# A change to a kernel

A Trainium2 kernel in raw Bass. Each change is traced through the code before it is run; then its result is given, and at the end why.

## The inputs

From the reference program:

~~~python
D_MODEL = 1024
BATCH = 1
SEQ = 512
DEPTH = 1
GRID_W = 64
CTX_LEN = 256
MIX_WIDTH = D_MODEL
POOL_WIDTH = MIX_WIDTH // 2
N_POOL_GROUPS = 4
POOL_GROUP_DIM = POOL_WIDTH // N_POOL_GROUPS
POOL_WINDOWS = (2, 4, 8, 16)
ATTN_WIDTH = MIX_WIDTH - POOL_WIDTH
N_HEADS = 8
HEAD_DIM = ATTN_WIDTH // N_HEADS
NA_KH = 8
NA_KW = 16
NA_QB = 16
NA_KB = 32
NA_NCB = GRID_W // NA_QB
D_FF = 4 * D_MODEL
N_MOD = 6
EPS = 1e-6
N_MEM = 256
MLA_HEADS = 4
QK_NOPE = 128
QK_ROPE = 64
QK_HEAD = QK_NOPE + QK_ROPE
V_HEAD = 128
Q_LORA = 384
KV_LORA = 256
ROPE_THETA = 10000.0
Q_BLOCK = 128
HG_HEADS = 4
HG_DK = 128
HG_DV = 128
HG_CHUNK = 64
MEM_HEADS = 4
MEM_HEAD_DIM = 128
MLA_WIDTH = MLA_HEADS * V_HEAD
HG_KWIDTH = HG_HEADS * HG_DK
HG_WIDTH = HG_HEADS * HG_DV
MEM_WIDTH = MEM_HEADS * MEM_HEAD_DIM
MIX_WIDTH_2 = MLA_WIDTH + HG_WIDTH + MEM_WIDTH
D_FF_2 = -(-8 * D_MODEL // (3 * 256)) * 256
IN_WIDTH = Q_LORA + KV_LORA + QK_ROPE + 2 * HG_KWIDTH + 2 * HG_WIDTH + MEM_WIDTH
def setup_inputs(seed=0):
    out = dict(first_inputs(seed))
    for name, value in second_inputs(seed + 1).items():
        if name != "x":
            out[name + "_2"] = value
    return out
def setup_inputs(seed=0):
    import zlib
    import numpy as np
    out = dict(_drawn_inputs(seed))
    spreads = {}
    factors = {'rpb': 8.0,
     'q_a_norm_2': 3.98,
     'mla_q_norm_2': 4.108,
     'mla_k_norm_2': 4.073,
     'hg_lb_logits_2': 8.0,
     'hg_out_norm_2': 4.307,
     'mem_q_norm_2': 3.57,
     'mla_out_norm_2': 3.622,
     'mem_out_norm_2': 3.83,
     'norm_ffn_2': 2.766}
    for name, (base, spread) in spreads.items():
        noise = np.random.default_rng([zlib.crc32(name.encode()), seed]).standard_normal(out[name].shape)
        drawn = base * np.exp(spread * noise) if base else spread * noise
        out[name] = __import__('jax').numpy.asarray(drawn.astype(out[name].dtype))
    for name, factor in factors.items():
        out[name] = (out[name] * factor).astype(out[name].dtype)
    return out
~~~

## The kernel

This version passes the check below. Parts that the changes do not touch are left out, as marked.

~~~python
import itertools
from collections import namedtuple
import numpy as np
import concourse.bass as bass
from concourse import mybir
F32 = mybir.dt.float32
F32R = mybir.dt.float32r
U8 = mybir.dt.uint8
I32 = mybir.dt.int32
ALU = mybir.AluOpType
ACT = mybir.ActivationFunctionType
AX = mybir.AxisListType.X
# ... lines 13 to 16 left out
NROW = 4
CB = 8
# ... lines 19 to 21 left out
    at = 0
# ... lines 23 to 31 left out
O_ID, O_PERM, O_NA, O_CAUSAL, O_INVF, NCST = 0, 128, 256, 1024, 1152, 1153
WIDE = {"w_in": (12, 16), "w_mem_kv_2": (4, 8), "w_in_2": (14, 18), "w_ukv_2": (4, 8)}
HALF = {"w_mlp_out": 16, "w_down_2": 11, "w_out_2": 4}
def plan_weights():
    plan = []
    def tile(name, m, ks, raw=False):
        plan.extend((name, k, m, raw) for k in ks)
    def wide(name, m0, ks):
# ... lines 40 to 48 stand in the diff
    group([("w_in", m) for m in range(6)], range(8))
    for m in range(6, 12):
        tile("w_in", m, range(8))
    wide("w_in", 12, range(8))
    group([("w_out", m) for m in range(4)], range(8))
# ... lines 54 to 57 left out
    for half in range(2):
# ... lines 59 to 80 left out
    for half in range(2):
# ... lines 82 to 94 left out
def _wide(name, m):
    lo, hi = WIDE.get(name, (0, 0))
    return lo <= m < hi
def _tables():
    place, split, count, final = {}, {}, [], {}
    for at, b in enumerate(PLAN):
# ... lines 101 to 106 left out
    for at, b in enumerate(PLAN):
# ... lines 108 to 114 left out
PLACE, SPLIT, COUNT, RAISED = _tables()
SPLIT_AT = list(SPLIT)
FIRST, PAIRS = 8, 24
ROW_PLACE = [p % NROW if p < 20 else 2 + p % 2 for p in range(PAIRS)]
def row_turn(p):
    return ROW_PLACE[:p + 1].count(ROW_PLACE[p])
# ... lines 121 to 133 left out
        self.engine, self.met = engine, {}
    def wait_ge(self, sem, value):
        if value > self.met.get(sem.name, 0):
            self.engine.wait_ge(sem, value)
            self.met[sem.name] = value
SIGNALS = (
# ... lines 140 to 154 left out
    "lat qp qp_sq qp_g kg k_sq kg_g rope_mm rope qn qn_sq q_n kn kn_sq k_n col col_sb vl_mm vl_a vl_v "
    "mix2_hi mix2 part x2_s x2 ga silu_g gm gu x_out"
).split()
Signals = namedtuple("Signals", SIGNALS)
def before(**stages):
# ... lines 160 to 172 stand in the diff
def rooted(name):
    return 2 * ROOTS.index(name) + 2
def logged(name):
    return 2 * ROOTS.index(name) + 1
def summed(name):
    return SUMMED.index(name) + 1
# ... lines 179 to 194 left out
KS = (0, 64, 192, 256)
def _banks():
    of, n = {}, 0
# ... lines 198 to 208 left out
    for half in range(2):
# ... lines 210 to 220 left out
    for half in range(2):
# ... lines 222 to 225 left out
BANK = _banks()
def build(nc, xt, xn, ctxt, memt, pos, wall, vec, cst, invc, hmask, rpbw, poolw, out):
# ... lines 228 to 230 left out
    row_in = (s.rows0, s.rows1, s.rows2, s.rows3)
    K = 1024
    base = 16512
    def at(name, offset, shape, dt=F32):
        return nc.alloc_sbuf_tensor_at(name, shape, dt, offset=base + offset)
    xT = at("xT", 0, [128, 8, 512])
    hH = at("hH", 16 * K, [128, 8, 512], F32R)
    hL = at("hL", 32 * K, [128, 8, 512], F32R)
# ... lines 239 to 241 left out
    tm = [at("tmp", (88 + 2 * i) * K, [128, 512]) for i in range(4)]
    rs = [at("rs", (96 + 2 * i) * K, [128, 512]) for i in range(2)]
    acc = [at("acc", (100 + 2 * i) * K, [128, 512]) for i in range(2)]
    t0 = 104 * K
    cs = at("cst", t0, [128, NCST])
    vecs = at("vecs", t0 + 4672, [128, NVEC])
    ones = at("ones", t0 + 5312, [128, 128])
    mod = at("mod", t0 + 5824, [128, 48, 2])
    coef = at("coef", t0 + 6208, [128, 5, 8])
# ... lines 251 to 253 left out
    R = t0 + 6656
# ... lines 255 to 258 left out
    hcH = at("hcH", R, [128, 8, 256], F32R)
    hcL = at("hcL", R + 8 * K, [128, 8, 256], F32R)
    vE = at("vE", R + 16 * K, [128, 4, 512])
    xc = vE[:, :, :].rearrange("p a (b t) -> p (a b) t", t=256)
    qT = at("qT", R + 24 * K, [128, 4, 512])
    kT = at("kT", R + 32 * K, [128, 4, 512])
    kcT = at("kcT", R + 40 * K, [128, 4, 256])
    vO = at("vO", R + 44 * K, [128, 3, 512])
    vC = at("vC", R + 50 * K, [128, 2, 512])
    up = at("up", R + 54 * K, [128, 4, 528])
    Q = R + 54 * K + 8448
    xq = at("xq", Q, [128, 8, 512])
# ... lines 271 to 277 stand in the diff
    bra = [at("bra", Q + 2880 * i, [128, 720]) for i in range(2)]
    bms = [at("bms", Q + 5760 + 3 * K * i, [128, 3, 256]) for i in range(2)]
    P1 = [at("P", Q + 11904 + 2 * K * i, [128, 512]) for i in range(3)]
    PT1 = [at("PTs", Q + 18048 + 2 * K * i, [128, 512]) for i in range(2)]
    kvM = at("kvM", R, [128, 4, 512])
# ... lines 283 to 292 left out
    Z = R + 30 * K
# ... lines 294 to 296 left out
    hm = at("hm", Z + 32 * K, [128, 8, 128], U8)
# ... lines 298 to 325 left out
    bank = [nc.alloc_psum_tensor(f"bank{i}", [128, 512], F32)[:, :] for i in range(8)]
    STAT = bank[7]
# ... lines 328 to 330 left out
    def vcs(name):
        p, n = VEC[name]
        return vecs[:, p:p + n]
    def view(ap, off, dims):
        return bass.AP(ap.tensor, ap.offset + off, [list(ap.ap[0])] + dims)
    ident = cs[:, O_ID:O_ID + 128]
    perm = cs[:, O_PERM:O_PERM + 128]
    cc = vcs("cc")
# ... lines 339 to 344 left out
    def turns():
        n = 0
        while True:
# ... lines 348 to 354 stand in the diff
        pe = Queue(nc.tensor)
        matmul, transpose = nc.tensor.matmul, nc.tensor.transpose
        freed = [None] * 8
        def claim(b):
            if freed[b]:
                pe.wait_ge(*freed[b])
            return bank[b]
        def weights(name, k, m, width=1):
# ... lines 363 to 365 left out
            lo, hi = p % CB * 128, (p % CB + width) * 128
# ... lines 367 to 371 left out
        def tile(name, m, ks, outs, part=None):
            for n, k in enumerate(ks):
# ... lines 374 to 376 left out
                for o, x in outs:
                    x_h, x_l, sem, value = x(k)
                    pe.wait_ge(sem, value)
                    mm = products(o, w_h, w_l, x_h, x_l, n == 0, n == len(ks) - 1)
                if raise_:
                    mm.then_inc(s.product, 1)
        def group(tiles, ks, x, outs, beside=None):
            for n, k in enumerate(ks):
                x_h, x_l, sem, value = x(k)
                pe.wait_ge(sem, value)
                for (name, m), o in zip(tiles, outs):
                    w_h, w_l, raise_ = weights(name, k, m)
                    mm = products(o, w_h, w_l, x_h, x_l, n == 0, n == len(ks) - 1)
                    if raise_:
                        mm.then_inc(s.product, 1)
                    if beside is not None:
                        beside(k, m)
        def rows(name, m0, ks, tokens, outs, beside=None):
            for n, k in enumerate(ks):
                w_h, w_l, raise_ = weights(name, k, m0, 4)
                for x, o in zip(tokens, outs):
                    x_h, x_l, sem, value = x(k)
                    pe.wait_ge(sem, value)
                    matmul(o, x_h, w_h, start=n == 0, stop=False)
                    matmul(o, x_h, w_l, start=False, stop=False)
                    mm = matmul(o, x_l, w_h, start=False, stop=n == len(ks) - 1)
                if raise_:
                    mm.then_inc(s.product, 1)
                if beside is not None:
                    beside(k)
        def statistic(name, parts, n=512):
            o = claim(7)
            for i, (sq, lo, hi) in enumerate(parts):
                mm = matmul(o[:, 0:n], ones[lo:hi, :], sq, start=i == 0, stop=i == len(parts) - 1)
            mm.then_inc(s.summed, 1)
            freed[7] = s.root, logged(name)
        def scores(a, i, parts):
            o = claim(a.sc(i))
            for lhsT, rhs, c0, c1, first, last in parts:
                mm = matmul(o[:, c0:c1], lhsT, rhs, start=first, stop=last)
            mm.then_inc(s.scores, 1)
            freed[a.sc(i)] = s.expd, a.base + i + 1
        def turn(a, i):
            o = claim(a.pt(i))
            pe.wait_ge(s.scaled, a.base + i + 1)
            for c in range(0, a.w(i), 128):
                mm = transpose(o[:, c:c + 128], a.P[i % 3][:, c:c + 128], ident)
            mm.then_inc(s.turned, 1)
            freed[a.pt(i)] = s.turned_sb, a.base + i + 1
        def weigh(a, i, o, values):
            pe.wait_ge(s.turned_sb, a.base + i + 1)
# ... lines 428 to 452 stand in the diff
            for j in range(8):
                mm = matmul(o[:, j:j + 1], macc[sec % 2][:, 128 * j:128 * j + 128], ones[:, 0:1], start=True, stop=True)
# ... lines 455 to 485 stand in the diff
            if m >= 6:
                tile("w_in", m, range(8), [(claim(BANK["w_in", m]), X1)])
            freed[BANK["w_in", m]] = s.q, m - 3
        for m in range(8, 12):
            b, b2, b3 = BANK["w_in", m], BANK["ctx", m], BANK["pool", m - 8]
            tile("w_in", m, range(8), [(claim(b), X1), (claim(b2)[:, 0:256], XC)])
# ... lines 492 to 498 left out
            freed[b3] = s.pool_y, g + 1
        late_columns(2)
# ... lines 501 to 510 stand in the diff
            pe.wait_ge(s.q, h // 2 + 1)
            pe.wait_ge(s.k, 2 * (h // 2) + 2)
            q_ = qT[r0:r0 + 64, h // 2, 128 * nb:128 * nb + 128]
            scores(near, i, [(q_, kT[r0:r0 + 64, h // 2, ks:ks + 256], 0, 256, True, True),
                             (q_, kcT[r0:r0 + 64, h // 2, :], 256, 512, True, True)])
        def near_values(i):
            h, nb = divmod(i, 4)
            r0, ks, b = 64 * (h % 2), KS[nb], near.o(i)
            if i % 8 == 0:
# ... lines 520 to 534 stand in the diff
            if 0 <= i - 3 < near.n:
                near_values(i - 3)
            if i in (4, 9):
                late_columns(3 if i == 4 else 4)
        def MX(k):
            return hH[:, k, :], hL[:, k, :], s.mix, MIXED[k]
        group([("w_out", m) for m in range(4)], range(8), MX, [claim(BANK["w_out", m]) for m in range(4)])
        for m in range(4):
            freed[BANK["w_out", m]] = s.y_sq, m + 1
        for m in range(4, 8):
# ... lines 545 to 548 left out
            if m == 5:
                pe.wait_ge(s.add_v, ADD_V.m + 7)
# ... lines 551 to 561 left out
        outs = [claim(BANK["mem_v", i]) for i in range(2)]
# ... lines 563 to 567 left out
        freed[7] = s.root, logged("pre_mlp")
# ... lines 569 to 572 left out
        for half in range(2):
# ... lines 574 to 596 left out
        group(fs, range(8), X3, [claim(BANK[t]) for t in fs])
# ... lines 598 to 827 left out
        for half in range(2):
# ... lines 829 to 848 left out
    def scalar_program():
# ... lines 850 to 852 left out
        held = [None] * 4
        def ahead(name, k, m, chunks=NHL):
            nonlocal split_n
            while split_n < reach(name, k, m, chunks):
                i = split_n
                c = SPLIT_AT[i]
                n = sum(b is not None for b in PLAN[c * CB:c * CB + CB]) * 128
                act.wait_ge(raw_in[i % NRAW], 16 * (i // NRAW + 1))
                if i >= NHL:
                    act.wait_ge(s.product, chunk_done(i - NHL))
                activation(wH[i % NHL][:, 0:n], raw[i % NRAW][:, 0:n], ACT.Copy).then_inc(s.w_hi, 1)
                split_n += 1
        def room(t):
            if held[t]:
                act.wait_ge(*held[t])
        def copy(dst, src, sem, scale=None):
            if scale is None:
                activation(dst, src, ACT.Copy).then_inc(sem, 1)
            else:
                activation(dst, src, ACT.Copy, scale=scale).then_inc(sem, 1)
        def root(name, features, dst, n=512, from_=None):
            if from_ is None:
                act.wait_ge(s.summed, summed(name))
            else:
                act.wait_ge(*from_)
            activation(dst[:, 0:n], STAT[:, 0:n], ACT.Ln, bias=eps[:, 0:1], scale=1.0 / features).then_inc(s.root, 1)
            act.wait_ge(s.root, logged(name))
            activation(dst[:, 0:n], dst[:, 0:n], ACT.Exp, scale=-0.5).then_inc(s.root, 1)
        def square(dst, src, sem):
            activation(dst, src, ACT.Square).then_inc(sem, 1)
        def exponent(a, i):
            g, w = a.base + i, a.w(i)
            act.wait_ge(s.top, g + 1)
            act.wait_ge(s.turned, max(a.base, g - 2))
            activation(a.P[i % 3][:, 0:w], bank[a.sc(i)][:, 0:w], ACT.Exp, bias=small[i % 6][:, 0:1], scale=a.scale,
                       accum_out=small[i % 6][:, 1:2]).then_inc(s.expd, 1)
        def turned(a, i):
            g, w = a.base + i, a.w(i)
            act.wait_ge(s.turned, g + 1)
            act.wait_ge(s.weighed, max(a.base, g - 1))
# ... lines 893 to 942 stand in the diff
                ahead("w_in", 7, m)
            act.wait_ge(s.product, done("w_in", 7, m))
            if m < 4:
                activation(up[:, m, 8:520].rearrange("p (r c) -> p c r", c=64),
                           bank[BANK["w_in", m]].rearrange("p (c r) -> p c r", r=8), ACT.Copy).then_inc(s.u, 1)
            elif m < 8:
                copy(qT[:, m - 4, :], bank[BANK["w_in", m]], s.q, 0.125)
            else:
                copy(kT[:, m - 8, :], bank[BANK["w_in", m]], s.k)
                copy(kcT[:, m - 8, :], bank[BANK["ctx", m]][:, 0:256], s.k)
# ... lines 953 to 977 stand in the diff
            n = i // 8
            act.wait_ge(s.weighed, i + 1)
            act.wait_ge(s.mix, max(0, MIXED[4 + n - 1]) if n else 0)
            activation(tm[0][:, :].rearrange("p (r c) -> p c r", c=64),
# ... lines 982 to 990 stand in the diff
            if 0 <= i - 3 < near.n:
                near_out(i - 3)
            if i % 4 == 1 and i < 16:
                g = i // 4
                act.wait_ge(s.pool_y, g + 1)
                copy(hH[:, g, :], up[:, g, 0:512], s.hi)
            if i in (10, 18, 26):
                ahead("w_out", (i - 10) // 4, 0, 1)
        def mixer_tile(m):
# ... lines 1000 to 1003 left out
            if m == 0:
                act.wait_ge(s.summed, summed("x"))
# ... lines 1006 to 1071 left out
        for half in range(2):
# ... lines 1073 to 1372 left out
        for half in range(2):
# ... lines 1374 to 1387 left out
    def vector_program():
        dve = Queue(nc.vector)
        tt, ts, stt = nc.vector.tensor_tensor, nc.vector.tensor_scalar, nc.vector.scalar_tensor_tensor
        late_n = 0
        def rest(low, src, high, sem):
            tt(low, src, high.bitcast(F32), ALU.subtract).then_inc(sem, 1)
        def late_rows(n):
            nonlocal late_n
            for _ in range(n):
                (sec, k), pair = divmod(late_n, 8), FIRST + late_n // 2
                place = ROW_PLACE[pair]
# ... lines 1399 to 1402 left out
                if k == 0:
                    dve.wait_ge(s.mod_sum, max(0, sec - 1))
                    ts(sums, w, ck, None, ALU.mult).then_inc(s.mod_acc, 1)
                else:
                    dve.wait_ge(s.mod_acc, late_n)
                    stt(out=sums, in0=w, scalar=ck, in1=sums, op0=ALU.mult, op1=ALU.add).then_inc(s.mod_acc, 1)
                late_n += 1
        def late_vector(sec):
            dve.wait_ge(s.mod_sum, sec - 1)
            tt(mod[:, 8 * sec:8 * sec + 8, 0], STAT[:, 0:8], vcs("b_mod")[:, 8 * sec:8 * sec + 8],
               ALU.add).then_inc(s.mod_late, 1)
        def top(a, i):
            g, w = a.base + i, a.w(i)
            b, sm = bank[a.sc(i)], small[i % 6]
            nc.vector.tensor_reduce(sm[:, 0:1], b[:, 0:w], AX, ALU.max, negate=True).then_inc(
                s.biased if a.scale != 1.0 else s.top, 1)
        def normalize(a, i):
# ... lines 1420 to 1422 left out
            dve.wait_ge(s.recip, g + 1)
            ts(a.P[i % 3][:, 0:w], a.P[i % 3][:, 0:w], sm[:, 2:3], None, ALU.mult).then_inc(s.scaled, 1)
# ... lines 1425 to 1480 stand in the diff
            src, length, step, i = up[:, g, :], 528, 1, 0
            dve.wait_ge(s.u, g + 1)
            dve.wait_ge(s.pad, 2)
            while step < w:
                o = pa[i % 2][:, 0:length - step]
                dve.wait_ge(s.pooled, n)
                tt(o, src[:, 0:length - step], src[:, step:length], ALU.add).then_inc(s.pooled, 1)
                src, length, step, i, n = pa[i % 2], length - step, 2 * step, i + 1, n + 1
            lo = w // 2
            dve.wait_ge(s.pooled, n)
            dve.wait_ge(s.pool_in, 32)
# ... lines 1492 to 1518 stand in the diff
        window(2)
        late_rows(4)
        window(3)
# ... lines 1522 to 1541 stand in the diff
                late_vector(3 if i == 6 else 4)
        late_rows(8)
        dve.wait_ge(s.mod_late, 3)
        tt(coef[:, 2, :], mod[:, 16:24, 0], vcs("g_post_mix"), ALU.mult).then_inc(s.coef_b, 1)
        stt(out=coef[:, 3, :], in0=mod[:, 32:40, 0], scalar=1.0, in1=vcs("g_pre_mlp"), op0=ALU.add,
            op1=ALU.mult).then_inc(s.coef_b, 1)
        for j in range(1, 8):
            dve.wait_ge(s.m_sq, j + 1)
            if j > 1:
                dve.wait_ge(s.add_v, ADD_V.m + j - 1)
            tt(acc[1][:, 0:256], acc[1][:, 0:256], tm[2 + j % 2][:, 0:256], ALU.add).then_inc(s.add_v, 1)
        late_vector(5)
        dve.wait_ge(s.root, rooted("mem"))
        dve.wait_ge(s.mix, 8)
        for j in range(9):
            if j < 8:
                if j >= 2:
                    dve.wait_ge(s.rest_g if j % 2 else s.rest_v, REST.hm + j // 2)
                stt(out=tm[j % 2][:, 0:256], in0=xm[:, j, :], scalar=vc("norm_mem_2", j), in1=rs[0][:, 0:256],
                    op0=ALU.mult, op1=ALU.mult).then_inc(s.full, 1)
# ... lines 1562 to 1618 left out
        for half in range(2):
# ... lines 1620 to 1907 left out
        for half in range(2):
# ... lines 1909 to 1922 left out
            for m in range(8):
                dve.wait_ge(s.product, done("w_down_2", 11 * half + 10, m))
                tt(xT[:, m, :], xT[:, m, :], bank[BANK["w_down_2", 8 * half + m]], ALU.add).then_inc(s.x_out, 1)
    def gpsimd_program():
        pool = Queue(nc.gpsimd)
        tt = nc.gpsimd.tensor_tensor
        split_n = 0
        def ahead(name, k, m, chunks=NHL):
            nonlocal split_n
            while split_n < reach(name, k, m, chunks):
                i = split_n
                c = SPLIT_AT[i]
                n = sum(b is not None for b in PLAN[c * CB:c * CB + CB]) * 128
                pool.wait_ge(s.w_hi, i + 1)
                tt(wL[i % NHL][:, 0:n], raw[i % NRAW][:, 0:n], wH[i % NHL][:, 0:n].bitcast(F32),
                   ALU.subtract).then_inc(s.w_lo, 1)
                split_n += 1
        def rest(low, src, high, sem):
            tt(low, src, high.bitcast(F32), ALU.subtract).then_inc(sem, 1)
# ... lines 1942 to 1977 stand in the diff
            pool.wait_ge(bias_in[h % 2], 16 * (h // 2 + 1))
            pool.wait_ge(s.cst_in, 16)
            if h >= 2:
                pool.wait_ge(s.biased, 4 * (h - 1))
            for n, j0 in enumerate((16, 8, 0)):
                src = bra[h % 2][:, :].rearrange("p (j f) -> p j f", f=15)[:, 16 - j0:48 - j0, 0:8][:, ::-1, ::-1]
                tt(bms[h % 2][:, n, :].rearrange("p (j f) -> p j f", f=8), src,
                   cs[:, O_NA + 256 * n:O_NA + 256 * n + 256].rearrange("p (j f) -> p j f", f=8),
                   ALU.add).then_inc(s.bias, 1)
# ... lines 1987 to 1990 left out
        for i in range(near.n + 3):
            if i % 8 == 2 and i > 2:
                n = i // 8 - 1
                pool.wait_ge(s.hi, HI.mix + MIXED[4 + n])
# ... lines 1995 to 2023 left out
        for half in range(2):
# ... lines 2025 to 2153 left out
        for half in range(2):
# ... lines 2155 to 2165 left out
    def sync_program():
        sp = Queue(nc.sync)
        def bias_load(h):
            if h >= 2:
                sp.wait_ge(s.bias, 3 * (h - 1))
            nc.sync.dma_start(bra[h % 2][:, :], rpbw[h]).then_inc(bias_in[h % 2], 16)
        def rows_load(*pairs):
# ... lines 2173 to 2179 stand in the diff
                                  ).then_inc(row_in[ROW_PLACE[p]], 16)
        def weights_load(i):
            if i >= NRAW:
                sp.wait_ge(s.w_lo, i - NRAW + 1)
# ... lines 2184 to 2205 stand in the diff
                                          vE[64 - 64 * h:128 - 64 * h, n + h, :]).then_inc(s.vo_in, 16)
                bias_load(2)
                bias_load(3)
            if i == first_out + NRAW:
                for h in range(4, 8):
                    bias_load(h)
                sp.wait_ge(s.mod_acc, 24)
                nc.sync.dma_start(xT[:, :, :], xn).then_inc(s.xn_in, 16)
            if i == first_out + NRAW + NHL:
                sp.wait_ge(s.weighed, 32)
                rows_load(20, 21, 22, 23)
            if i == first_f + NRAW:
                sp.wait_ge(s.lo, LO.b + 32)
                for n in range(2):
                    nc.sync.dma_start(tm[n][:, :], hmask[:, 4 * n:4 * n + 4, :].rearrange("p l t -> p (l t)")
                                      ).then_inc(row_in[n], 16)
# ... lines 2222 to 2237 left out
def _constants():
    cst = np.zeros((128, NCST), np.float32)
# ... lines 2240 to 2244 left out
    for n, (nb, c0) in enumerate(((0, 0), (1, 8), (3, 32))):
# ... lines 2246 to 2282 left out
    mats.update(w_in_2=w2, w_uq_2=uq, w_ukv_2=ukv)
# ... lines 2284 to 2305 left out
    cst, invc, hmask = _constants()
# ... lines 2307 to 2324 left out
~~~

## The check

Each version is built for the chip and then run in the instruction-level simulator with its race detector on. The run must end, and the outputs must be finite and agree with the reference within bounds. A version can fail by a data race, a semaphore race, a deadlock, NaN or inf, wrong values, a read of memory that it has not written, or a refusal by the build. The simulator fills memory that was never written with NaN and refuses most reads of bytes that still belong to an earlier tile.

## Change 1, to the kernel above

~~~diff
--- before.py
+++ after.py
@@ -40,9 +40,9 @@
         plan.extend((name, k, m0 + j, False) for k in ks for j in range(4))
     def group(tiles, ks):
         plan.extend((name, k, m, False) for k in ks for name, m in tiles)
-    for half in range(2):
+    for quarter in range(4):
         for k in range(8):
-            plan.extend(("w_mod", k, 8 * sec + 4 * half + j, True) for sec in range(2) for j in range(4))
+            plan.extend(("w_mod", k, 8 * sec + 2 * quarter + j, True) for sec in range(2) for j in range(2))
     for sec in range(2, 6):
         for k in range(8):
             plan.extend(("w_mod", k, 8 * sec + j, True) for j in range(8))
@@ -160,13 +160,16 @@
     n = [0, *itertools.accumulate(stages.values())]
     return namedtuple("Before", stages)(*n[:-1])
 SQ = before(x=8, c=8, xt=8, f=8, h3=8, lat=5, om=4, x2=12)
-ADD_V = before(x=3, c=7, m=7, h3=7)
-ADD_G = before(x=3, y=7, f=7, lat=3, om=3, x2=10)
-HI = before(h1=8, hc=8, mix=8, hm=8, h2=8, b=32, h3=8, lat=5, ml=4, h4=8, fb=22)
+ADD_V = before(c=7, m=7, h3=7)
+ADD_G = before(y=7, f=7, lat=3, om=3, x2=10)
+HI = before(first=16, mix=8, hm=8, h2=8, b=32, h3=8, lat=5, ml=4, h4=8, fb=22)
 MULT = before(hc=8, h2=8)
-FULL = before(h1=8, hc=8, hm=8, h2=8)
-REST = before(h1=4, hc=4, hm=4, h2=4)
+FULL = before(first=16, hm=8, h2=8)
+REST = before(first=8, hm=4, h2=4)
 LO = before(b=32, h3=8, lat=5, ml=4, h4=8, fb=22)
+NORMS = [("x", 0), ("x", 2), ("x", 4), ("ctx", 0), ("ctx", 2), ("x", 6), ("ctx", 4), ("ctx", 6)]
+def normed(which, j):
+    return NORMS.index((which, j - j % 2))
 ROOTS = ("x ctx mem mix pre_mlp mk0 mk1 mk2 mk3 post_mlp h3 mq0 mq1 mq2 mq3 hg0 hg1 hg2 hg3 lq lk q0 q1 q2 q3 "
          "k0 k1 k2 k3 om ol ffn").split()
 SUMMED = [n for n in ROOTS if n != "pre_mlp"]
@@ -271,7 +274,8 @@
     rows_ = [at("rows", at_, [128, 2, CB * 128]) for at_ in (0, 8 * K, Q + 18176, R + 46 * K)]
     mrow = [at("mrow", R + (24 + 2 * i) * K, [128, 512]) for i in range(2)]
     cond = at("cond", R + 28 * K, [128, 8, 32])
-    sel = at("sel", R + 29 * K, [128, 4])
+    sel = at("sel", R + 29 * K, [128, 3, 2])
+    xsq = at("xsq", R, [128, 8, 512])
     pa = [at("pa", Q + 2112 * i, [128, 528]) for i in range(2)]
     icn = at("icn", Q + 4224, [128, 4, 512])
     pw = at("pw", Q + 4224 + 8 * K, [128, 4, 128])
@@ -348,7 +352,7 @@
             yield n % 4
             n += 1
     NA = namedtuple("NA", "n base w sc pt o P PT scale")
-    near = NA(32, 0, lambda i: 512, lambda i: 4 + i % 3, lambda i: 2 + i % 2, lambda i: i // 8 % 2, P1, PT1, 1.0)
+    near = NA(32, 0, lambda i: 512, lambda i: 4 + (i + 2) % 3, lambda i: 2 + i % 2, lambda i: i // 8 % 2, P1, PT1, 1.0)
     memory = NA(16, MEM0, lambda i: 256, lambda i: i % 2, lambda i: 2, lambda i: 3, P2, PT2, 128.0 ** -0.5)
     latent = NA(16, LAT0, lambda i: 128 * (i % 4 + 1), lambda i: (0, 1, 6)[i % 3], lambda i: 2, lambda i: 3, P3, PT3, 192.0 ** -0.5)
     def tensor_program():
@@ -428,25 +432,25 @@
             for n, v in enumerate(values):
                 mm = matmul(o, v, a.PT[i % 2][:, 128 * n:128 * n + 128], start=n == 0, stop=n == len(values) - 1)
             mm.then_inc(s.weighed, 1)
-        def first_rows(n):
-            half, k = divmod(n, 8)
-            p = ROW_PLACE[n // 2]
-            pe.wait_ge(row_in[p], 16 * row_turn(n // 2))
+        def first_rows(p):
+            quarter, half = divmod(p, 2)
+            place = ROW_PLACE[p]
+            pe.wait_ge(row_in[place], 16 * row_turn(p))
             pe.wait_ge(s.silu_c, 1)
-            pe.wait_ge(s.mod_row, half)
-            for i in range(2):
-                g = 32 * (2 * i + k % 2)
-                mm = matmul(bank[6][g:g + 32, :], cond[:, k, :], rows_[p][:, n % 2, 512 * i:512 * i + 512],
-                            start=k < 2, stop=k >= 6)
+            pe.wait_ge(s.mod_row, quarter)
+            for i in range(4):
+                mm = matmul(bank[6][32 * i:32 * i + 32, :], cond[:, 4 * half + i, :],
+                            rows_[place][:, i // 2, 512 * (i % 2):512 * (i % 2) + 512], start=half == 0, stop=half == 1)
             mm.then_inc(s.mod_mm, 1)
-        def first_columns(half):
+        def first_columns(quarter):
             o = claim(7)
             pe.wait_ge(s.sel, 3)
-            pe.wait_ge(s.mod_row, half + 1)
+            pe.wait_ge(s.mod_row, quarter + 1)
             for j in range(4):
-                mm = matmul(o[:, 4 * j:4 * j + 4], mrow[half][:, 128 * j:128 * j + 128], sel[:, :], start=True, stop=True)
+                mm = matmul(o[:, 2 * j:2 * j + 2], mrow[quarter % 2][:, 128 * j:128 * j + 128], sel[:, 2, :], start=True,
+                            stop=True)
             mm.then_inc(s.mod_col, 1)
-            freed[7] = s.mod_ab, 2 * half + 2
+            freed[7] = s.mod_ab, quarter + 1
         def late_columns(sec):
             o = claim(7)
             pe.wait_ge(s.mod_acc, 8 * (sec - 1))
@@ -455,31 +459,31 @@
             mm.then_inc(s.mod_sum, 1)
             freed[7] = s.mod_late, sec - 1
         pe.wait_ge(s.ones, 3)
-        for n in range(4):
-            first_rows(n)
-        pe.wait_ge(s.add_g, ADD_G.x + 3)
-        pe.wait_ge(s.add_v, ADD_V.x + 3)
-        statistic("x", [(acc[0][:, :], 0, 128), (acc[1][:, :], 0, 128)])
-        for n in range(4, 8):
-            first_rows(n)
+        o = claim(7)
+        for j in range(8):
+            pe.wait_ge(s.sq, SQ.x + j + 1)
+            mm = matmul(o, ones[:, :], xsq[:, j, :], start=j == 0, stop=j == 7)
+        mm.then_inc(s.summed, 1)
+        freed[7] = s.root, logged("x")
+        first_rows(0)
+        first_rows(1)
         first_columns(0)
-        freed[6] = s.mod_row, 2
+        freed[6] = s.mod_row, 4
         def X1(k):
-            return hH[:, k, :], hL[:, k, :], s.rest_g if k % 2 else s.rest_v, REST.h1 + k // 2 + 1
+            return hH[:, k, :], hL[:, k, :], s.rest_g if k % 2 else s.rest_v, REST.first + normed("x", k) + 1
         def XC(k):
-            return hcH[:, k, :], hcL[:, k, :], s.rest_g if k % 2 else s.rest_v, REST.hc + k // 2 + 1
-        def second_half(k, m):
-            if (k, m) in ((0, 5), (1, 2), (1, 5), (2, 2)):
-                n = 8 + 2 * ((0, 5), (1, 2), (1, 5), (2, 2)).index((k, m))
-                first_rows(n)
-                first_rows(n + 1)
-            if (k, m) == (3, 0):
-                first_columns(1)
-            if (k, m) == (6, 5):
+            return hcH[:, k, :], hcL[:, k, :], s.rest_g if k % 2 else s.rest_v, REST.first + normed("ctx", k) + 1
+        def other_quarters(k, m):
+            if k in (0, 2, 4) and m == 3:
+                first_rows(k + 2)
+                first_rows(k + 3)
+            if k in (0, 2, 4) and m == 5:
+                first_columns(k // 2 + 1)
+            if (k, m) == (3, 3):
                 pe.wait_ge(s.add_v, ADD_V.c + 7)
                 statistic("ctx", [(acc[1][:, 0:256], 0, 128)], 256)
         first = [("w_in", m) for m in range(6)]
-        group(first, range(8), X1, [claim(BANK[t]) for t in first], second_half)
+        group(first, range(8), X1, [claim(BANK[t]) for t in first], other_quarters)
         for m in range(4):
             freed[BANK["w_in", m]] = s.u, m + 1
         for m in range(4, 8):
@@ -501,10 +505,14 @@
         def tokens(h_h, h_l, x, n):
             return [lambda k, i=i: (h_h[:, k, 128 * i:128 * i + 128], h_l[:, k, 128 * i:128 * i + 128], *x(k)[2:])
                     for i in range(n)]
-        outs = [claim(i) for i in range(6)]
-        rows("w_in", 12, range(8), tokens(hH, hL, X1, 4) + tokens(hcH, hcL, XC, 2), outs)
-        for i in range(6):
-            freed[i] = (s.v_a if i % 2 else s.v_v), i // 2 + 1
+        def first_scores(k):
+            if k == 6:
+                near_scores(0)
+        def value_rows_of_first():
+            outs = [claim(i) for i in range(6)]
+            rows("w_in", 12, range(8), tokens(hH, hL, X1, 4) + tokens(hcH, hcL, XC, 2), outs, first_scores)
+            for i in range(6):
+                freed[i] = (s.v_a if i % 2 else s.v_v), (2, 2, 3, 3, 1, 1)[i]
         def near_scores(i):
             h, nb = divmod(i, 4)
             r0, ks = 64 * (h % 2), KS[nb]
@@ -520,15 +528,17 @@
                 claim(b)
             pe.wait_ge(s.v_a, 3)
             pe.wait_ge(s.v_v, 3)
-            pe.wait_ge(s.vo_in, 96)
+            if ks % 128:
+                pe.wait_ge(s.vo_in, 96)
             local = [(vE, ks // 128 + n) if ks % 128 == 0 else (vO, (ks - 64) // 128 + n) for n in range(2)]
             v_ = [a[:, n, 64 * h:64 * h + 64] for a, n in local]
             v_ += [vC[:, n, 64 * h:64 * h + 64] for n in range(2)]
             weigh(near, i, bank[b][r0:r0 + 64, 128 * nb:128 * nb + 128], v_)
             if i % 8 == 7:
                 freed[b] = s.attended, i // 8 + 1
+        value_rows_of_first()
         for i in range(near.n + 3):
-            if i < near.n:
+            if 0 < i < near.n:
                 near_scores(i)
             if 0 <= i - 2 < near.n:
                 turn(near, i - 2)
@@ -893,50 +903,55 @@
             copy(a.PT[i % 2][:, 0:w], bank[a.pt(i)][:, 0:w], s.turned_sb)
         nc.scalar.dma_start(vecs[:, :], vec).then_inc(s.vec_in, 16)
         nc.scalar.dma_start(cs[:, 0:O_NA], cst[:, 0:O_NA]).then_inc(s.ident_in, 16)
-        act.wait_ge(s.ones, 3)
-        act.wait_ge(s.vec_in, 16)
-        activation(cond[:, :, 0:2], cc.rearrange("p (k c) -> p k c", c=2), ACT.Silu).then_inc(s.silu_c, 1)
-        activation(cc, cc, ACT.Silu).then_inc(s.silu_c, 1)
-        nc.scalar.preload_act_table_set("natural_log_exp_and_others")
+        nc.scalar.preload_act_table_set("silu_and_others")
         for j in range(8):
             act.wait_ge(s.xq1_in if j >= 4 else s.xq0_in, 16)
-            if j < 2:
-                square(acc[j][:, :], xq[:, j, :], s.sq)
-            else:
-                t = 2 + j % 2
-                room(t)
-                square(tm[t][:, :], xq[:, j, :], s.sq)
-                held[t] = (s.add_v, ADD_V.x + j // 2) if j % 2 else (s.add_g, ADD_G.x + j // 2)
+            square(xsq[:, j, :], xq[:, j, :], s.sq)
+            if j == 3:
+                act.wait_ge(s.ones, 3)
+                act.wait_ge(s.vec_in, 16)
+                activation(cond[:, :, 0:2], cc.rearrange("p (k c) -> p k c", c=2), ACT.Silu).then_inc(s.silu_c, 1)
+                activation(cc, cc, ACT.Silu).then_inc(s.silu_c, 1)
+        nc.scalar.preload_act_table_set("natural_log_exp_and_others")
         root("x", 1024, rs[0])
         def first_norm(j):
-            act.wait_ge(s.coef_a, 2 * (j // 4) + 2)
+            act.wait_ge(s.coef_a, j // 2 + 1)
             act.wait_ge(s.x_scaled, j + 1)
             activation(hH[:, j, :], xq[:, j, :], ACT.Identity, bias=mod[:, j, 0:1],
                        scale=coef[:, 0, j:j + 1]).then_inc(s.hi, 1)
+        def context_high(j):
+            act.wait_ge(s.mult, MULT.hc + j + 1)
+            activation(hcH[:, j, :], tm[j % 2][:, 0:256], ACT.Identity, bias=mod[:, j, 1:2],
+                       scale=coef[:, 1, j:j + 1]).then_inc(s.hi, 1)
         ahead("w_in", 0, 0, 1)
         first_norm(0)
         first_norm(1)
         ahead("w_in", 0, 0, 2)
         first_norm(2)
         first_norm(3)
-        nc.scalar.dma_start(xc, ctxt).then_inc(s.ctx_in, 16)
-        nc.scalar.dma_start(cs[:, O_NA:], cst[:, O_NA:]).then_inc(s.cst_in, 16)
         ahead("w_in", 0, 0, 3)
-        ahead("w_in", 4, 0, 1)
-        ahead("w_in", 4, 0, 2)
-        for j in range(4, 8):
-            first_norm(j)
-        ahead("w_in", 4, 0, 3)
+        act.wait_ge(s.ctx_in, 16)
         for j in range(8):
-            act.wait_ge(s.ctx_in, 16)
             if j == 0:
-                act.wait_ge(s.summed, summed("x"))
                 square(acc[1][:, 0:256], xc[:, 0, :], s.sq)
             else:
                 t = 2 + j % 2
                 room(t)
                 square(tm[t][:, 0:256], xc[:, j, :], s.sq)
                 held[t] = s.add_v, ADD_V.c + j
+        nc.scalar.dma_start(cs[:, O_NA:], cst[:, O_NA:]).then_inc(s.cst_in, 16)
+        ahead("w_in", 4, 0, 1)
+        first_norm(4)
+        first_norm(5)
+        ahead("w_in", 4, 0, 2)
+        root("ctx", 1024, rs[1], 256)
+        for j in range(4):
+            context_high(j)
+        first_norm(6)
+        first_norm(7)
+        ahead("w_in", 4, 0, 3)
+        for j in range(4, 8):
+            context_high(j)
         ahead("w_in", 7, 6, 1)
         def projected(m):
             if m >= 6:
@@ -953,25 +968,18 @@
                 g = m - 8
                 act.wait_ge(s.pool_mm, g + 1)
                 copy(up[:, g, 0:512], bank[BANK["pool", g]], s.pool_y, vc("pool_scale", g))
-        root("ctx", 1024, rs[1], 256)
         act.wait_ge(s.pad, 2)
-        for j in range(8):
-            act.wait_ge(s.mult, MULT.hc + j + 1)
-            activation(hcH[:, j, :], tm[j % 2][:, 0:256], ACT.Identity, bias=mod[:, j, 1:2],
-                       scale=coef[:, 1, j:j + 1]).then_inc(s.hi, 1)
-            if j == 3:
-                ahead("w_in", 7, 6, 2)
-                projected(0)
-                projected(1)
-        for m in range(2, 12):
+        for m in range(12):
             projected(m)
         for k in range(8):
             ahead("w_in", k, 12)
+        act.wait_ge(s.rest_g, REST.first + 8)
+        exponent(near, 0)
         act.wait_ge(s.product, done("w_in", 7, 15))
+        act.wait_ge(s.mod_acc, 24)
+        copy(vC[:, 1, :], bank[5], s.v_a)
         copy(vE[:, 1, :], bank[1], s.v_a)
         copy(vE[:, 3, :], bank[3], s.v_a)
-        act.wait_ge(s.mod_acc, 24)
-        copy(vC[:, 1, :], bank[5], s.v_a)
         def near_out(i):
             if i % 8 < 7:
                 return
@@ -982,9 +990,8 @@
                        bank[near.o(i)].rearrange("p (c r) -> p c r", r=8), ACT.Copy).then_inc(s.attended, 1)
             act.wait_ge(s.attended, n + 1)
             copy(hH[:, 4 + n, :], tm[0][:, :], s.hi)
-        act.wait_ge(s.rest_g, REST.hc + 4)
         for i in range(near.n + 3):
-            if i < near.n:
+            if 0 < i < near.n:
                 exponent(near, i)
             if 0 <= i - 2 < near.n:
                 turned(near, i - 2)
@@ -1425,56 +1432,84 @@
         nc.vector.memset(ones[:, :], 1.0).then_inc(s.ones, 1)
         nc.vector.memset(eps[:, :], EPS).then_inc(s.ones, 1)
         nc.vector.memset(cond[:, :, :], 0.0).then_inc(s.ones, 1)
-        for j in (3, 5, 7):
-            dve.wait_ge(s.sq, SQ.x + j + 1)
-            dve.wait_ge(s.add_v, ADD_V.x + j // 2 - 1)
-            tt(acc[1][:, :], acc[1][:, :], tm[3][:, :], ALU.add).then_inc(s.add_v, 1)
         dve.wait_ge(s.ident_in, 16)
-        nc.vector.memset(sel[:, :], 0.0).then_inc(s.sel, 1)
-        dve.wait_ge(s.sel, 1)
         for i in range(2):
-            g = slice(64 * i, 64 * i + 64)
-            tt(sel[g, 2 * i:2 * i + 2], ident[g, 64 * i:64 * i + 2], ident[g, 64 * i + 32:64 * i + 34],
-               ALU.add).then_inc(s.sel, 1)
+            tt(sel[:, i, :], ident[:, 64 * i:64 * i + 2], ident[:, 64 * i + 32:64 * i + 34], ALU.add).then_inc(s.sel, 1)
+        dve.wait_ge(s.sel, 2)
+        tt(sel[:, 2, :], sel[:, 0, :], sel[:, 1, :], ALU.add).then_inc(s.sel, 1)
         dve.wait_ge(s.vec_in, 16)
-        def first_vectors(half):
-            dve.wait_ge(s.mod_mm, 8 * half + 8)
-            nc.vector.tensor_copy(mrow[half][:, :], bank[6]).then_inc(s.mod_row, 1)
-        def first_coefficients(half):
-            f0 = 4 * half
-            dve.wait_ge(s.mod_col, half + 1)
-            for sec in range(2):
-                tt(mod[:, 8 * sec + f0:8 * sec + f0 + 4, :],
-                   STAT[:, 0:16].rearrange("p (j s c) -> p j s c", s=2, c=2)[:, :, sec, :],
-                   view(vcs("b_mod"), 8 * sec + f0, [[1, 4], [0, 2]]), ALU.add).then_inc(s.mod_ab, 1)
-            dve.wait_ge(s.mod_ab, 2 * half + 2)
-            for c in range(2):
-                stt(out=coef[:, c, f0:f0 + 4], in0=mod[:, 8 + f0:12 + f0, c], scalar=1.0,
-                    in1=vcs("g_pre_mix")[:, f0:f0 + 4], op0=ALU.add, op1=ALU.mult).then_inc(s.coef_a, 1)
-        def first_norm(half):
-            dve.wait_ge(s.coef_a, 2 * half + 2)
-            for j in range(4 * half, 4 * half + 4):
-                dve.wait_ge(s.x_scaled, j + 1)
-                if j >= 2:
-                    dve.wait_ge(s.rest_g if j % 2 else s.rest_v, REST.h1 + j // 2)
-                t = tm[j % 2][:, :]
-                ts(t, xq[:, j, :], coef[:, 0, j:j + 1], mod[:, j, 0:1], ALU.mult, ALU.add).then_inc(s.full, 1)
-                if j % 2 == 0:
-                    dve.wait_ge(s.hi, HI.h1 + j + 1)
-                    dve.wait_ge(s.full, FULL.h1 + j + 1)
-                    rest(hL[:, j, :], t, hH[:, j, :], s.rest_v)
+        def first_vectors(quarter):
+            dve.wait_ge(s.mod_mm, 2 * quarter + 2)
+            dve.wait_ge(s.mod_col, max(0, quarter - 1))
+            nc.vector.tensor_copy(mrow[quarter % 2][:, :], bank[6]).then_inc(s.mod_row, 1)
+        def first_coefficients(quarter):
+            f0 = 2 * quarter
+            dve.wait_ge(s.mod_col, quarter + 1)
+            tt(view(mod[:, f0, :], 0, [[16, 2], [2, 2], [1, 2]]),
+               STAT[:, 0:8].rearrange("p (s j c) -> p s j c", j=2, c=2),
+               view(vcs("b_mod"), f0, [[8, 2], [1, 2], [0, 2]]), ALU.add).then_inc(s.mod_ab, 1)
+            dve.wait_ge(s.mod_ab, quarter + 1)
+            stt(out=view(coef[:, 0, f0:f0 + 2], 0, [[8, 2], [1, 2]]),
+                in0=view(mod[:, 8 + f0, :], 0, [[1, 2], [2, 2]]), scalar=1.0,
+                in1=view(vcs("g_pre_mix"), f0, [[0, 2], [1, 2]]), op0=ALU.add, op1=ALU.mult).then_inc(s.coef_a, 1)
+        def scaled(j):
+            tt(xq[:, j, :], xq[:, j, :], rs[0][:, :], ALU.mult).then_inc(s.x_scaled, 1)
+        def first_norm(quarter):
+            n = normed("x", 2 * quarter)
+            dve.wait_ge(s.coef_a, quarter + 1)
+            dve.wait_ge(s.x_scaled, 2 * quarter + 2)
+            for i in range(2):
+                j = 2 * quarter + i
+                dve.wait_ge(s.rest_g if i else s.rest_v, REST.first + n)
+                ts(tm[i][:, :], xq[:, j, :], coef[:, 0, j:j + 1], mod[:, j, 0:1], ALU.mult, ALU.add).then_inc(s.full, 1)
+                if i == 0:
+                    dve.wait_ge(s.hi, HI.first + 2 * n + 1)
+                    dve.wait_ge(s.full, FULL.first + 2 * n + 1)
+                    rest(hL[:, j, :], tm[0][:, :], hH[:, j, :], s.rest_v)
+        def context_norm(j0):
+            n = normed("ctx", j0)
+            dve.wait_ge(s.root, rooted("ctx"))
+            for i in range(2):
+                dve.wait_ge(s.rest_g if i else s.rest_v, REST.first + n)
+                tt(tm[i][:, 0:256], xc[:, j0 + i, :], rs[1][:, 0:256], ALU.mult).then_inc(s.mult, 1)
+            for i in range(2):
+                j, t = j0 + i, tm[i][:, 0:256]
+                dve.wait_ge(s.hi, HI.first + 2 * n + i + 1)
+                dve.wait_ge(s.mult, MULT.hc + j + 1)
+                ts(t, t, coef[:, 1, j:j + 1], mod[:, j, 1:2], ALU.mult, ALU.add).then_inc(s.full, 1)
+                if i == 0:
+                    dve.wait_ge(s.full, FULL.first + 2 * n + 1)
+                    rest(hcL[:, j, :], t, hcH[:, j, :], s.rest_v)
         dve.wait_ge(s.root, rooted("x"))
-        for half in range(2):
-            for j in range(4 * half, 4 * half + 4):
-                tt(xq[:, j, :], xq[:, j, :], rs[0][:, :], ALU.mult).then_inc(s.x_scaled, 1)
-            first_vectors(half)
-            first_coefficients(half)
-            first_norm(half)
+        scaled(0)
+        scaled(1)
+        first_vectors(0)
+        first_coefficients(0)
+        first_norm(0)
+        scaled(2)
+        scaled(3)
+        first_vectors(1)
+        first_coefficients(1)
+        first_norm(1)
         for j in range(1, 8):
             dve.wait_ge(s.sq, SQ.c + j + 1)
             if j > 1:
                 dve.wait_ge(s.add_v, ADD_V.c + j - 1)
             tt(acc[1][:, 0:256], acc[1][:, 0:256], tm[2 + j % 2][:, 0:256], ALU.add).then_inc(s.add_v, 1)
+        scaled(4)
+        scaled(5)
+        first_vectors(2)
+        first_coefficients(2)
+        first_norm(2)
+        context_norm(0)
+        context_norm(2)
+        scaled(6)
+        scaled(7)
+        first_vectors(3)
+        first_coefficients(3)
+        first_norm(3)
+        context_norm(4)
+        context_norm(6)
         def window(g):
             w = (2, 4, 8, 16)[g]
             n = POOL_STEPS[g - 1] if g else 0
@@ -1492,27 +1527,6 @@
             tt(icn[:, g, :], src[:, 8 - lo:520 - lo], icn[:, g, :], ALU.mult).then_inc(s.pooled, 1)
             dve.wait_ge(s.pooled, n + 1)
             tt(icn[:, g, :], icn[:, g, :], up[:, g, 8:520], ALU.subtract).then_inc(s.pooled, 1)
-        def context_norm(j0):
-            def scale(j):
-                dve.wait_ge(s.root, rooted("ctx"))
-                if j >= 2:
-                    dve.wait_ge(s.rest_g if j % 2 else s.rest_v, REST.hc + j // 2)
-                tt(tm[j % 2][:, 0:256], xc[:, j, :], rs[1][:, 0:256], ALU.mult).then_inc(s.mult, 1)
-            def shift(j):
-                t = tm[j % 2][:, 0:256]
-                dve.wait_ge(s.hi, HI.hc + j + 1)
-                dve.wait_ge(s.mult, MULT.hc + j + 1)
-                ts(t, t, coef[:, 1, j:j + 1], mod[:, j, 1:2], ALU.mult, ALU.add).then_inc(s.full, 1)
-                if j % 2 == 0:
-                    dve.wait_ge(s.full, FULL.hc + j + 1)
-                    rest(hcL[:, j, :], t, hcH[:, j, :], s.rest_v)
-            scale(j0)
-            scale(j0 + 1)
-            shift(j0)
-            shift(j0 + 1)
-        dve.wait_ge(s.rest_g, REST.h1 + 4)
-        for j in range(0, 8, 2):
-            context_norm(j)
         window(0)
         window(1)
         late_rows(4)
@@ -1522,20 +1536,23 @@
         late_rows(8)
         late_vector(2)
         late_rows(8)
+        def near_top(i):
+            h, nb = divmod(i, 4)
+            o = bank[near.sc(i)][:, 0:256]
+            dve.wait_ge(s.scores, i + 1)
+            dve.wait_ge(s.bias, 3 * h + 3)
+            tt(o, o, bms[h % 2][:, (0, 1, 1, 2)[nb], :], ALU.add).then_inc(s.biased, 1)
+            dve.wait_ge(s.biased, i + 1)
+            top(near, i)
+        near_top(0)
         dve.wait_ge(s.product, done("w_in", 7, 15))
+        dve.wait_ge(s.mod_acc, 24)
+        nc.vector.tensor_copy(vC[:, 0, :], bank[4]).then_inc(s.v_v, 1)
         nc.vector.tensor_copy(vE[:, 0, :], bank[0]).then_inc(s.v_v, 1)
         nc.vector.tensor_copy(vE[:, 2, :], bank[2]).then_inc(s.v_v, 1)
-        dve.wait_ge(s.mod_acc, 24)
-        nc.vector.tensor_copy(vC[:, 0, :], bank[4]).then_inc(s.v_v, 1)
         for i in range(near.n + 3):
-            if i < near.n:
-                h, nb = divmod(i, 4)
-                o = bank[near.sc(i)][:, 0:256]
-                dve.wait_ge(s.scores, i + 1)
-                dve.wait_ge(s.bias, 3 * h + 3)
-                tt(o, o, bms[h % 2][:, (0, 1, 1, 2)[nb], :], ALU.add).then_inc(s.biased, 1)
-                dve.wait_ge(s.biased, i + 1)
-                top(near, i)
+            if 0 < i < near.n:
+                near_top(i)
             if 0 <= i - 1 < near.n:
                 normalize(near, i - 1)
             if i in (6, 11):
@@ -1942,36 +1959,34 @@
         def add_squares(sums, j, there, first):
             pool.wait_ge(there, first + j + 1)
             tt(sums, sums, tm[2 + j % 2][:, :], ALU.add).then_inc(s.add_g, 1)
-        for j in (2, 4, 6):
-            if j > 2:
-                pool.wait_ge(s.add_g, ADD_G.x + j // 2 - 1)
-            add_squares(acc[0][:, :], j, s.sq, SQ.x)
-        def first_norm(j):
-            pool.wait_ge(s.full, FULL.h1 + j + 1)
-            pool.wait_ge(s.hi, HI.h1 + j + 1)
-            rest(hL[:, j, :], tm[1][:, :], hH[:, j, :], s.rest_g)
+        def first_rest(which, j):
+            low, high = (hL[:, j, :], hH[:, j, :]) if which == "x" else (hcL[:, j, :], hcH[:, j, :])
+            n = normed(which, j)
+            pool.wait_ge(s.full, FULL.first + 2 * n + 2)
+            pool.wait_ge(s.hi, HI.first + 2 * n + 2)
+            rest(low, tm[1][:, 0:512 if which == "x" else 256], high, s.rest_g)
         ahead("w_in", 0, 0, 1)
-        first_norm(1)
+        first_rest("x", 1)
         ahead("w_in", 0, 0, 2)
-        first_norm(3)
+        first_rest("x", 3)
         ahead("w_in", 0, 0, 3)
         ahead("w_in", 4, 0, 1)
+        first_rest("x", 5)
         ahead("w_in", 4, 0, 2)
-        first_norm(5)
-        first_norm(7)
+        first_rest("ctx", 1)
+        first_rest("ctx", 3)
+        first_rest("x", 7)
         ahead("w_in", 4, 0, 3)
-        pool.wait_ge(s.hi, HI.h1 + 8)
-        pool.wait_ge(s.full, FULL.h1 + 8)
+        n = normed("x", 6)
+        pool.wait_ge(s.hi, HI.first + 2 * n + 2)
+        pool.wait_ge(s.full, FULL.first + 2 * n + 2)
         nc.gpsimd.dma_start(pw[:, :, :], poolw).then_inc(s.pool_in, 16)
         nc.gpsimd.dma_start(icn[:, :, :], invc.partition_broadcast(128)).then_inc(s.pool_in, 16)
         nc.gpsimd.memset(up[:, :, 0:8], 0.0).then_inc(s.pad, 1)
         nc.gpsimd.memset(up[:, :, 520:528], 0.0).then_inc(s.pad, 1)
+        first_rest("ctx", 5)
+        first_rest("ctx", 7)
         ahead("w_in", 7, 6, 1)
-        for j in (1, 3, 5, 7):
-            if j == 5:
-                ahead("w_in", 7, 6, 2)
-            pool.wait_ge(s.full, FULL.hc + j + 1)
-            rest(hcL[:, j, :], tm[1][:, 0:256], hcH[:, j, :], s.rest_g)
         for m in range(6, 12):
             ahead("w_in", 7, m)
         def bias(h):
@@ -2173,7 +2188,7 @@
             for p in pairs:
                 q = row_ahead(p)
                 if q is not None and q < FIRST:
-                    sp.wait_ge(s.mod_mm, 2 * q + 2)
+                    sp.wait_ge(s.mod_mm, q + 1)
                 elif q is not None:
                     sp.wait_ge(s.mod_acc, 2 * (q - FIRST) + 2)
                 nc.sync.dma_start(rows_[ROW_PLACE[p]][:, :, :], wall[2 * p:2 * p + 2].rearrange("c p n -> p c n")
@@ -2184,22 +2199,26 @@
             nc.sync.dma_start(raw[i % NRAW][:, :], wall[SPLIT_AT[i]]).then_inc(raw_in[i % NRAW], 16)
         nc.sync.dma_start(xq[:, 0:4, :], xt[:, 0:4, :]).then_inc(s.xq0_in, 16)
         nc.sync.dma_start(xq[:, 4:8, :], xt[:, 4:8, :]).then_inc(s.xq1_in, 16)
-        rows_load(0, 1, 2, 3)
+        rows_load(0, 1)
         weights_load(0)
         weights_load(1)
+        rows_load(2, 3)
+        weights_load(2)
+        nc.sync.dma_start(xc, ctxt).then_inc(s.ctx_in, 16)
         rows_load(4, 5)
-        weights_load(2)
+        weights_load(3)
+        weights_load(4)
         rows_load(6, 7)
         first_v, first_out = number("w_in", 0, 12), number("w_out", 0, 0)
         first_f = number("w_in_2", 0, 10)
-        for i in range(3, len(SPLIT)):
+        for i in range(5, len(SPLIT)):
             if i == first_v + NRAW:
                 sp.wait_ge(s.pool_mm, 4)
                 bias_load(0)
                 bias_load(1)
             if i == first_out + 2:
-                sp.wait_ge(s.v_a, 2)
-                sp.wait_ge(s.v_v, 2)
+                sp.wait_ge(s.v_a, 3)
+                sp.wait_ge(s.v_v, 3)
                 for n in range(3):
                     for h in range(2):
                         nc.sync.dma_start(vO[64 * h:64 * h + 64, n, :],
~~~

### Trace

1. Hunks in order.
 - Plan: `w_mod` for sections 0 and 1 goes from halves to quarters.
 - Count tables: `first=16` replaces h1/hc; `ADD_V.x` and `ADD_G.x` go; `NORMS` is added.
 - Buffers: `sel` becomes [128,3,2]; `xsq` is new at R, 16 KiB.
 - `near.sc` rotates to start at bank 6.
 - PE: `first_rows`, `first_columns`, the x statistic, `other_quarters`, `near_scores(0)` inside the value rows, new `freed` values, conditional `vo_in`.
 - Scalar: silu after four squares, context work earlier, `exponent(near, 0)` before the value copies.
 - Vector: quarters, normed pairs, `near_top(0)` early, vC first.
 - GpSimd: `first_rest` order.
 - Sync: load order, loop from 5, `v_a`/`v_v` 3.

2. Does the new plan match `first_rows`? Per quarter there are 8 k × 4 entries = 32, and four quarters give 128, the old total, so FIRST = 8 pairs stands. Pair p holds 16 entries, which are four k of 512 columns. Pair 1 is quarter 0, half 1: i=2 reads `rows_[1][:, 1, 0:512]` with `cond[:, 6, :]`, entries 8..11, k=6. Quadrant i gets k=i (start) then k=4+i (stop). The starts lie in different quadrants, which the Trainium skill's PSUM page treats as separate zero regions. Correct.

3. Does the column sum hold? `sel[:, i]` adds identity columns 64i and 64i+32; `sel[:, 2]` adds both after `wait_ge(s.sel, 2)`, so partition p has a one at p mod 32 = 0 or 1. All of `sel` is written, although the memset is gone. Output columns 2j:2j+2 are ordered (sec, j, c). `mod` steps 16, 2, 1 and `b_mod` steps 8, 1, 0 match; `coef` steps 8, 1 against `mod` steps 1, 2 gives (c, j). Correct.

4. `mrow` has two slots. Quarter 2 rewrites slot 0 after `mod_col` 1, quarter 3 slot 1 after `mod_col` 2. Bank 6 is rewritten only after `mod_row` equals the quarter. Bank 7 passes x statistic (root), columns 0, 1, 2 (`mod_ab` 1, 2, 3), ctx statistic, columns 3. Each `claim(7)` carries its wait.

5. Memory of `xsq`: R to R+16K, shared with `hcH` and `hcL`. The first `hcH` write comes after `root("ctx")`, after the x sum was waited for; `hcL` writes wait for `s.hi`. `xc` starts at R+16K and `mrow` at R+24K, so neither overlaps. `xsq[:, j]` is squared before PE reads it through `SQ.x + j + 1`.

6. Pair order. DVE runs x0, x2, x4, c0, c2, x6, c4, c6, as in `NORMS`. Scalar `hi`: x0..3 is 1..4, x4,5 is 5,6, c0..3 is 7..10, x6,7 is 11,12, c4..7 is 13..16. For x6, n=5, so hi 11 and full 11: agrees. GpSimd takes x1, x3, x5, c1, c3, x7, c5, c7 with 2n+2. `tm[0]` and `tm[1]` are rewritten only at `rest_v`/`rest_g` n. In context pairs the in-place `ts` waits for `hi`, so Scalar has read first. Context high values need coefficients 0..3 (`coef_a` 3 already waited) and 4..7 (`coef_a` 4 already waited). Clean.

7. Deadlock in the opening? PE at (0,5) needs `mod_row` 2: DVE reaches it after `first_norm(0)`, which needs `hi` 1. At (2,5) it needs `mod_row` 3: DVE first adds ctx squares, which Scalar makes after its third split and `ctx_in`; that load has no wait of its own. Split 3 waits for chunk 0's products, finished at k=1. Split 4 waits for chunk 1, finished at (2,3). The ctx statistic at (3,3) then lets `root("ctx")` go, with chunks 0..2 enough. PE at (4,5) needs `mod_row` 4, after c0 and c2, which need `hi` 7..10 and `rest_g` 4; Scalar and GpSimd supply these after split 4, before the sixth split. No step asks for k=5. The chain is acyclic.

8. Row loads: pair 6 reuses place 2 after `mod_mm` 3, one increment per pair, so `q + 1` is right. `weights_load(3)` and `(4)` precede rows 6,7 and at most wait on early `w_lo`. Rows 8 to 19 are loaded in left-out loop lines, now from i=5.

9. Early score. `near_scores(0)` uses bank 4 + 2 % 3 = 6, outside the value rows' banks 0..5, after `claim(6)` and q/k waits. DVE's `near_top(0)` waits for scores 1 and bias 3. `bias_load(0)` sits at first_v + NRAW, after `pool_mm` 4. Could sync block before it on `v_a` 3, which now hangs behind the exponent? That wait stands at first_out + 2; the value rows fill 32 / 8 = 4 chunks, so it is first_v + 6. The 40 KiB between `hL` and `tmp`, at 4 KiB a chunk, suggest NRAW no larger than 6; the definition is left out.

10. Scalar splits through `ahead("w_in", 7, 12)` before the exponent, so PE's k=7 row does not need the exponent. `P1[0]` at Q+11904 lies over `xq` and `pw`; `rest_g` +8 and `pool_mm` 4 order those readers. `PT1` over rows place 2 is written after `mod_acc` 24.

11. Value copies: vC, vE0/1, vE2/3 give 1, 2, 3 on each semaphore; `freed` for banks 0..5 is (2,2,3,3,1,1), matching. vC overlaps rows place 3, and `mod_acc` 24 comes first. The `vO` load waits for 3, hence after it too. i=0 has ks=0, so it reads only `vE` and `vC`; i=1 (ks=64) keeps the `vo_in` wait. Scores 1 and 2 take banks 4, 5 at first copies; score 3 takes bank 6 after `expd` 1.

12. `preload_act_table_set("silu_and_others")`: the set's existence is not shown; the Trainium skill's list of ScalarE sets is partial. Square is listed there among cheap functions, and a load before each needing activation is normally placed by the back end.

13. Every renumbered count agrees. The riskiest new access is score 0 in bank 6 with its early exponent into `P1[0]`; `claim(6)`, `wait_ge(s.pool_mm, g + 1)` and `wait_ge(s.rest_g, REST.first + 8)` close it. Residual doubt lies in left-out loop lines and the table name. The forecast is a pass.

Verdict before the run: it passes the check (chance of passing: 83 in 100).

### Result

The version passed the check. It also gave the right result on a Trainium2 chip.

## Why change 1 passed

A near version failed with a data race:

~~~text
RaceCondition: Single-core race (core 0)
READ(vE_91) without proper synchronization with prior op WRITE(vE_91) which is DVE instruction #113, but this READ is only synchronized with DVE instructions through #112. The current op is SDMA packets on HWDGE queue of SP (qSPDynamicHW) engines 0,1,2,3,4,5,6,7,8,9,10,11,12,13,14,15 (#46 on engine 0).
Prior Instruction I-9563 : DVE TensorCopy out=[dt.float32@vE_91_set+1024:[[2048, 128], [1, 512]]] in=[dt.float32@bank2_set:[[512, 128], [1, 512]]]  update:S[s_v_v]++1
[cut]
~~~

From that version to this one:

~~~diff
--- before.py
+++ after.py
@@ -2218,6 +2218,6 @@
                 bias_load(1)
             if i == first_out + 2:
-                sp.wait_ge(s.v_a, 2)
-                sp.wait_ge(s.v_v, 2)
+                sp.wait_ge(s.v_a, 3)
+                sp.wait_ge(s.v_v, 3)
                 for n in range(3):
                     for h in range(2):
~~~

The easiest place to break is the copy of the value rows into `vO`. The change moves `vC` to the front. On the Vector engine bank 4 goes to `vC[:, 0, :]`, then bank 0 to `vE[:, 0, :]`, then bank 2 to `vE[:, 2, :]`, each with `.then_inc(s.v_v, 1)`. The Scalar engine does the same for `vC[:, 1, :]`, `vE[:, 1, :]` and `vE[:, 3, :]` on `s.v_a`. The `vE` blocks therefore stand at counts 2 and 3; in the old order they stood at 1 and 2, so a wait for 2 was enough there.

The SP load reads `vE[64 - 64 * h:128 - 64 * h, n + h, :]` for n = 0..2 and h = 0..1, which is blocks 0 to 3. `sp.wait_ge(s.v_a, 3)` and `sp.wait_ge(s.v_v, 3)` put all four blocks before it.

The near version kept 2. Its message names the pair: the SP read of `vE_91` is ordered only through DVE #112, while #113 writes offset 1024 (2 × 512, block 2) from `bank2_set` and raises `s_v_v`. The same gap for block 3 under `s.v_a` is likely; the message does not name it. The rule comes from code and message: a wait covers only the increments up to its count, so a wait left at the old count no longer covers a producer moved past that count.

The trace in hindsight. Step 11 decided it: "give 1, 2, 3 on each semaphore", with "the `vO` load waits for 3". The recount agrees, and the step does put blocks 2 and 3 at the third increment, but it used that wait only to place the `vO` load after `mod_acc` 24 and did not say that the load reads those blocks. Step 13 named score 0 as the riskiest access; the near run points to the `vO` load instead.

No step about order or counts proved false. Step 12 misreads its source: the Trainium skill's ScalarE page names relu, copy, identity and abs as the cheap functions of every set, and not Square, which it lists in the 1-ULP row of its precision table. The verdict did not depend on that.

Steps 8 and 9 rested on left-out loop lines and a guessed bound on NRAW, step 7 on unprinted chunk counts, step 12 on a table name whose set is not shown. The simulator pass settles these for the build and the run; the separate chip run gave the right result.

To carry over. When copies that raise one semaphore are reordered, recount at every waiter which increment now stands for the buffer it reads, DMA loads on other queues included.
